# A change to a kernel

A Trainium2 kernel in raw Bass. Each change is traced through the code before it is run; then its result is given, and at the end why.

## The inputs

From the reference program:

~~~python
D_MODEL = 1024
BATCH = 1
SEQ = 1024
DEPTH = 1
DEC_BATCH = 8
DEC_SEQ = 8
PAST_LEN = 2048
PAGE_SIZE = 128
HEAD_DIM = 64
A_WIDTH = D_MODEL // 2
N_HEADS_A = A_WIDTH // HEAD_DIM
IDX_HEADS = 4
IDX_DIM = 64
IDX_SCALE = (IDX_HEADS * IDX_DIM) ** -0.5
ATT_SCALE = HEAD_DIM ** -0.5
TOPK_MAX = 256
Q_BLOCK = 128
REL_BUCKETS = 32
REL_MAX_DIST = 128
HEAD_B = 64
B_WIDTH = D_MODEL // 2
N_HEADS_B = B_WIDTH // HEAD_B
D_DECAY = 64
D_AAA = 64
D_GATE = 128
GN_EPS = 64e-5
D_FF = 4 * D_MODEL
RMS_EPS = 1e-6
RWKV_SPLIT = (B_WIDTH, D_DECAY, B_WIDTH, B_WIDTH, D_AAA, D_GATE)
RWKV_COLS = 3 * B_WIDTH + D_DECAY + D_AAA + D_GATE
RWKV_OFF = 3 * A_WIDTH + IDX_HEADS * IDX_DIM + IDX_DIM + IDX_HEADS
SPLIT_SIZES = (A_WIDTH, A_WIDTH, A_WIDTH, IDX_HEADS * IDX_DIM, IDX_DIM, IDX_HEADS, RWKV_COLS, D_MODEL, D_MODEL)
N_COLS = RWKV_OFF + RWKV_COLS + 2 * D_MODEL
kernel_name = 'hybrid_dsa_rwkv7_gated_step'
~~~

The reference program's inputs, by name, type and shape:

~~~text
x_prompt: float32 [1, 1024, 1024]
x_sample: float32 [8, 8, 1024]
cache_k: float32 [160, 128, 8, 64]
cache_v: float32 [160, 128, 8, 64]
cache_idx_k: float32 [160, 128, 64]
state_wkv: float32 [8, 8, 64, 64]
state_shift: float32 [8, 1024]
page_table: int32 [8, 16]
rel_bias: float32 [32, 8]
norm_mix: float32 [1024]
w_in: float32 [1024, 5700]
rwkv_mu: float32 [1792]
rwkv_w0: float32 [512]
rwkv_w2: float32 [64, 512]
rwkv_a0: float32 [512]
rwkv_a2: float32 [64, 512]
rwkv_g2: float32 [128, 512]
rwkv_k_k: float32 [512]
rwkv_k_a: float32 [512]
rwkv_r_k: float32 [8, 64]
rwkv_ln_w: float32 [512]
rwkv_ln_b: float32 [512]
w_branch_a: float32 [512, 1024]
w_branch_b: float32 [512, 1024]
w_out: float32 [1024, 1024]
norm_mlp: float32 [1024]
w_mlp_in: float32 [1024, 4096]
w_mlp_out: float32 [4096, 1024]
norm_final: float32 [1024]
~~~

## The kernel

This version passes the check below. Parts that the changes do not touch are left out, as marked.

~~~python
import itertools
from contextlib import ExitStack
import concourse.bass as bass
import numpy as np
from concourse import mybir
F32 = mybir.dt.float32
BF16 = mybir.dt.bfloat16
I32 = mybir.dt.int32
ALU = mybir.AluOpType
ACT = mybir.ActivationFunctionType
AX = mybir.AxisListType
ds = bass.ds
# ... lines 13 to 34 left out
class Prog:
# ... lines 36 to 46 left out
    def ps(self, name, shape, stack):
        return stack.enter_context(self.nc.psum_tensor(self._name(name), shape, F32))
# ... lines 49 to 70 left out
class Chain:
    def __init__(self, eng, sem):
        self.eng, self.sem, self.n, self.seen = eng, sem, 0, 0
    def mark(self, ins):
        self.n += 1
        ins.then_inc(self.sem, 1)
# ... lines 77 to 80 left out
    def done(self, ins):
        self.mark(ins)
        self.wait()
    def restart(self):
        assert self.seen == self.n, "wait before the loop, and at the end of its body"
# ... lines 86 to 121 left out
def load_and_norm(nc, p, x_prompt, x_sample, state_shift, gain, w_in):
# ... lines 123 to 127 left out
    xt = p.sb("xT", [128, 2, KO, 128], stack=own)
# ... lines 129 to 131 left out
    const_made, neg_made, g_in, eps_set, squared, rooted, chain, scaled, h_turned, h_kept, x_turned, x_kept = (p.sem("ln_" + n) for n in (
# ... lines 133 to 137 left out
    with own, nc.Block() as block:
        @block.sync
        def _(sp):
            for n in range(NI):
                if n >= RING:
                    sp.wait_ge(scaled, n - RING + 1)
                    sp.wait_ge(x_turned, n - RING + 1)
# ... lines 145 to 149 left out
            sp.wait_ge(x_turned, NI - RING + 1)
# ... lines 151 to 166 left out
        def _(pe):
            def turn_h(n):
                pe.wait_ge(scaled, n + 1)
                if n >= 2:
                    pe.wait_ge(h_kept, 2 * n - 2)
# ... lines 172 to 175 left out
            def turn_x(n):
                r = W[n] if n < NI else TS + NB
                pe.wait_ge(x_in[n % RING], 16 * (n // RING + 1) + (16 if n == NI else 0))
                if n >= 2:
                    pe.wait_ge(x_kept, 2 * n - 2)
# ... lines 181 to 183 left out
                ins.then_inc(x_turned, 1)
# ... lines 185 to 189 left out
        def _(act):
# ... lines 191 to 196 left out
            def keep_x(n):
                act.wait_ge(x_turned, n + 1)
                if n >= 2:
                    act.wait_ge(p.x_stored[n % 2], 16 * (n // 2))
                for half in range(2):
                    src = xp_[:, n % 2, half * 512:half * 512 + 512].rearrange("p (k t) -> p k t", k=4)
                    nc.scalar.copy(xt[:, n % 2, 4 * half:4 * half + 4, 0:W[n]], src[:, :, 0:W[n]]).then_inc(x_kept, 1)
                if n == NI:
                    src = xp_[:, n % 2, :].rearrange("p (k t) -> p k t", k=KO)[:, :, TS:TS + NB]
                    nc.scalar.copy(p.hT[:, :, NT:NTX], src).then_inc(x_kept, 1)
                act.wait_ge(x_kept, 2 * n + 2)
                act.dma_start(xt_d[:, :, n * 128:n * 128 + W[n]], xt[:, n % 2, :, 0:W[n]]).then_inc(p.x_stored[n % 2], 16)
# ... lines 209 to 217 left out
            act.wait_ge(x_kept, 2 * N + 1)
# ... lines 219 to 221 left out
        def _(dve):
# ... lines 223 to 231 left out
            def keep_h(n):
                dve.wait_ge(h_turned, n + 1)
                for half in range(2):
                    src = hp[:, n % 2, half * 512:half * 512 + 512].rearrange("p (k t) -> p k t", k=4)[:, :, 0:W[n]]
                    gains = g[:, 4 * half:4 * half + 4].rearrange("p (k o) -> p k o", o=1).to_broadcast([128, 4, W[n]])
                    V.tensor_tensor(p.hT[:, 4 * half:4 * half + 4, n * 128:n * 128 + W[n]], src, gains, ALU.mult)\
                        .then_inc(h_kept, 1)
# ... lines 239 to 244 left out
            dve.wait_ge(h_kept, 2 * N)
# ... lines 246 to 264 left out
def project_score_select(nc, p, w_in, rel_bias, one_hot, idxk_prompt, idxk_sample, cache_idx_k, page_table, shift_prompt,
# ... lines 266 to 299 left out
    B = p.ps("first_banks", [128, 8, 512], own)
# ... lines 301 to 306 left out
    S = {n: p.sem("ps_" + n) for n in names}
# ... lines 308 to 347 left out
    with own, nc.Block() as block:
        @block.sync
        def _(sp):
# ... lines 351 to 363 left out
            def once():
# ... lines 365 to 405 left out
                sp.dma_start(p.h_d.rearrange("k p t -> p k t"), p.hT[:, :, 0:NT]).then_inc(S["h_kept"], 16)
# ... lines 407 to 454 left out
            sp.wait_ge(S["h_kept"], 16)
# ... lines 456 to 613 left out
        def _(act):
            def keep():
                for n, (_, width, blk) in enumerate(blocks):
                    m_ = n - 5
                    for c, (t0, m) in enumerate(CHX):
# ... lines 619 to 631 left out
                        nc.scalar.copy(dst[:, t0:t0 + m], B[0:width, 6 + q % 2, 0:m]).then_inc(S["kept"], 1)
# ... lines 633 to 637 left out
            def keep_last():
                yield 10.5
                act.wait_ge(S["last_turned"], 1)
                nc.scalar.copy(last[:, :], B[0:1 + NB, 2:4, :].rearrange("p a c -> p (a c)")).then_inc(S["last_kept"], 1)
# ... lines 642 to 657 left out
            def keep_keys():
                for b in range(NB):
                    for half in range(2):
# ... lines 661 to 664 left out
                        nc.scalar.copy(kt[:, b % 2, half * 512:half * 512 + 512], B[:, half, :]).then_inc(S["kt_made"], 1)
# ... lines 666 to 672 left out
            def keep_pairs():
                for u in range(NPR):
                    for step in BY_ACT2:
                        for c in range(2):
# ... lines 677 to 686 left out
                            nc.scalar.copy(target(u, step, c), product(u, step, c)).then_inc(S["u_act"], 1)
# ... lines 688 to 702 left out
        def _(dve):
# ... lines 704 to 711 left out
            V.tensor_copy(rbb[:, :, :], rb[:, :].rearrange("p (h o) -> p h o", o=1).to_broadcast([BUCKETS, HA, 128]))\
# ... lines 713 to 724 left out
            for u, (i, h, c, n) in enumerate(units):
# ... lines 726 to 735 left out
                if h == IH - 1 and i < NI and c + n == (i + 1) * 128:
                    j, whole = SEARCHED.index(i), p.sc[:, S_OFF[i]:S_OFF[i] + (i + 1) * 128]
                    dve.wait_ge(S["added"], u + 1)
                    ch.mark(V.tensor_reduce(p.lo[:, j:j + 1], whole, AX.X, ALU.min))
# ... lines 740 to 743 left out
            for b in range(NB):
# ... lines 745 to 751 left out
                wt = qws[:, s, 32:64].rearrange("p (o c) -> p o c", o=1).to_broadcast([128, NPG // 2, 32])
# ... lines 753 to 766 left out
            ch.mark(V.tensor_reduce(p.lo[0:TS, j:j + 1], p.ss[0:TS, :], AX.X, ALU.min))
# ... lines 768 to 777 left out
            def rounds():
                for r in range(ROUNDS):
# ... lines 780 to 789 left out
                    ch.mark(V.tensor_scalar(up[:, :], cnt[:, :], float(TOPK), None, ALU.is_ge))
                    ch.done(V.tensor_scalar(down[:, :], cnt[:, :], float(TOPK), None, ALU.is_lt))
                    ch.mark(V.copy_predicated(p.lo[:, :], up[:, :], mid[:, :]))
                    ch.done(V.copy_predicated(p.hi[:, :], down[:, :], mid[:, :]))
            def finish():
                at = SELECT + ROUND * ROUNDS
                yield at
                for i in range(NI):
                    if i not in SEARCHED:
                        if i:
                            ch.mark(V.memset(p.mask[:, M_OFF[i]:M_OFF[i] + i * 128], 0.0))
                        ch.mark(V.tensor_copy(p.mask[:, M_OFF[i] + i * 128:M_OFF[i + 1]], p.neg_p[:, :]))
                for q, (j, m, x) in enumerate(tiles[-1:] + tiles[:-1]):
# ... lines 803 to 808 left out
                    ch.mark(V.scalar_tensor_tensor(out=t, in0=x, scalar=p.lo[0:m, j:j + 1], in1=a,
# ... lines 810 to 812 left out
                    ch.done(V.tensor_tensor_scan(r, t, zeros[0:m, 0:1].to_broadcast([m, n]), 0.0, ALU.add, ALU.add))
# ... lines 814 to 826 left out
            def add_pairs():
                for u in range(NPR):
                    for step in BY_DVE2:
                        for c in range(2):
# ... lines 831 to 833 left out
                            to = target(u, step, c)
                            V.tensor_tensor(to, to, product(u, step, c), ALU.add).then_inc(S["u_dve"], 1)
# ... lines 836 to 850 left out
            def weight_sums():
                for u in range(NPR):
# ... lines 853 to 858 left out
                    ch.mark(V.tensor_tensor(s2, s1, a11, ALU.subtract))
# ... lines 860 to 867 left out
SERIES, LV = 3, 2
def rwkv_constants():
# ... lines 870 to 878 left out
    eye = np.eye(128, dtype=np.float32)
    parts = {"tri": np.concatenate([half(strict), half(incl)] * 2, 1),
             "tri_s": np.concatenate([(a * same)[:, :TS] for a in (strict, incl, strict, incl)], 1),
             "within": quad(np.concatenate([strict.T[0:32, 0:32] * (s_ // 8 == t_ // 8)[0:32, 0:32],
                                            strict[0:32, 0:32] * (s_ // 8 == t_ // 8)[0:32, 0:32]], 1)),
             "lev": np.concatenate([quad(m[0:32, 0:32]) for m in lev[3:5]], 1), "eye32": quad(eye[0:32, 0:32]),
             "eye64": half(eye),
             "lev_s": np.concatenate([m[:, 0:TS] for m in lev[0:3]], 1), "lev0_T": lev[0].T[:, 0:TS].copy()}
# ... lines 887 to 904 left out
def rwkv(nc, p, a, wkv_prompt, wkv_sample, const_d):
# ... lines 906 to 911 left out
    def const(n):
        return cst[:, at[n][0]:at[n][1]]
# ... lines 914 to 932 left out
    xx = sb("X_XT_by_quads", [128, 2, 2, 8, 32])
    x, xt = xx[:, :, 0, :, :], xx[:, :, 1, :, :]
# ... lines 935 to 938 left out
    ent = wax[:, 1, 0, :, :].rearrange("p j c -> p (j c)").rearrange("p (a n c) -> p a n c", a=2, n=8)
    carried = sb("carry_and_gain_of_chunk", [128, 2, 8, 64])
    mi, nf = carried[:, 0, :, :], carried[:, 1, :, :]
    pm = carried[:, 0, :, :].rearrange("p n c -> p (n c)").rearrange("p (a n c) -> p a n c", a=2, n=8)
# ... lines 943 to 952 left out
    sg_ = xx.rearrange("p a b n c -> p (a b n c)")[0:TS, 0:1024].rearrange("p (h c) -> p h c", h=2)
    uvm = wax.rearrange("p a g j c -> p (a g j c)")[0:TS, :].rearrange("p (a h c) -> p a h c", a=2, h=2)
    eps_gn, warm = sb("eps_gn", [128, 1]), sb("sigmoid_of_eps", [128, HP])
    hc, gw = gate_sides(p)
    gr = sb("gate_rows", [128, 2, 384])
    B = p.ps("rwkv_banks", [128, 8, 512], own)
    GB, FB, SB, WXB, EB, TB, YB = 0, 1, 2, 3, 4, 6, 7
    AB, IB, SA = (2, 4, 2, 4), (7, 5), (3, 5)
    MADE = 2 + 2 * SERIES + 2 * LV + 2
    NU = 2 * KO * len(CH)
# ... lines 963 to 969 stand in the diff
             "pool", "dve", "gate_made", "gate_kept", "next_rows", "next_pages")
    S = {n: p.sem("rw_" + n) for n in names}
    gate_w, h_in = p.w_ready[0:2], p.w_ready[2:4]
    before = [16 * sum(len(parts) for parts, _, _ in projection_blocks(w_in)[0:DIRECT][n::W_SLOTS]) for n in range(W_SLOTS)]
    gate_out = [p.sem(f"rw_gate_out{b}") for b in range(2)]
    WHOLE = {"pe_za": (1, 2, 3), "pe_zb": (4, 5, 3), "pe_ss": (7, 1, 2), "gn_mean": (FB, YB, EB), "gn_var": (FB, YB, EB),
             "pe_g": (SB, WXB, 5), "pe_bon": ()}
    HS = [slice(64 * h, 64 * h + 64) for h in range(2)]
    Q = [slice(32 * q, 32 * q + 32) for q in range(4)]
    CROSS = ((0, 0), (1, 1), (0, 1), (1, 0))
# ... lines 980 to 986 left out
    def hop_at(i, s):
        return T * i + SERIES_AT + 6.0 * s
# ... lines 989 to 1001 left out
    for i_ in range(HP):
        slots += [(T * i_ + x_, 2) for x_ in (1.5, 4.5)]
        slots += [(hop_at(i_, s) + x_, n) for s in range(SERIES + 1) for x_, n in ((0.5, 3), (3.5, 2))]
        slots += [(level_at(i_, l) + x_, n) for l in range(LV) for x_, n in ((0.5, 1), (2.5, 2), (4.5, 2), (6.5, 1))]
# ... lines 1006 to 1012 left out
        done = len(gate_keys)
# ... lines 1014 to 1020 left out
    with own, nc.Block() as block:
# ... lines 1022 to 1097 left out
        def _(pe):
            MM = nc.tensor.matmul
            def gates():
                for q, key in enumerate(gate_keys):
# ... lines 1102 to 1104 left out
                    if k_ == 0:
# ... lines 1106 to 1110 left out
                        if n >= late:
                            pe.wait_ge(S["rows_kept"], 2 * NI * HP)
                            pe.wait_ge(S["av_kept"], 4 * HP)
# ... lines 1114 to 1189 left out
            def by_quad(bank, o, left, right, quads=range(4)):
                for n in range(8):
                    for q in quads:
                        ins = MM(B[Q[q], bank, o + n * 32:o + n * 32 + 32], left(n, q), right(n, q), start=True, stop=True)
                return ins
            def of(t, L):
                return lambda n, q: t[Q[q], L, n, :]
            def diagonal(L):
                return lambda n, q: aa[Q[q], 8 * L + n, 0, 32 * (q % 2):32 * (q % 2) + 32]
            def unfold(i, L):
                pe.wait_ge(S["a_kept"], i * 8 + 4 * L + 4)
# ... lines 1201 to 1221 stand in the diff
                    pe.wait_ge(S["h_kept"], i * 4 + 2 + L + 1)
                else:
                    pe.wait_ge(S["x_kept"], i * 2 * LV + 2 * (l - 1) + L + 1)
# ... lines 1225 to 1231 stand in the diff
                for n in range(8):
                    for e in range(2):
                        ins = MM(B[Q[2 * e + 1], IB[L], n * 32:n * 32 + 32], aa[Q[2 * e], 8 * L + n, 0, 32:64],
                                 x[Q[2 * e], L, n, :], start=True, stop=True)
                ins.then_inc(S["p_made"], 1)
            def last_x(i, L):
                pe.wait_ge(S["xw_kept"], i * 16 + 2 * L + 2)
                for n in range(8):
                    for e in range(2):
                        ins = MM(B[Q[2 * e], IB[L], n * 32:n * 32 + 32], pm[Q[2 * e + 1], L, n, :],
                                 xt[Q[2 * e + 1], L, n, :], start=True, stop=True)
                ins.then_inc(S["x_made"], 1)
            def turn(i, t):
                kt, bt, ar = kts[i % 2], bts[i % 2], ars[i % 2]
                if t:
                    pe.wait_ge(S["rows_kept"], i * 2 * NI + 2 * t)
                    if t in (4, 6):
                        pe.wait_ge(S["av_kept"], i * 4 + (2 if t == 4 else 3))
                else:
                    pe.wait_ge(S["v_mixed"], i + 1)
# ... lines 1252 to 1258 left out
                ins.then_inc(S["turned"], 1)
            def weigh_values(i, g):
                pe.wait_ge(S["rows_kept"], i * 2 * NI + max(8, 4 * g + 4))
                if g:
                    pe.wait_ge(S["av_kept"], i * 4 + g)
# ... lines 1264 to 1268 left out
                ins.then_inc(S["av_made"], 1)
            def invert(i, g):
                pe.wait_ge(S["av_kept"], i * 4 + g + 1)
                if g:
                    pe.wait_ge(S["wx_kept"], i * 4 + g)
                if g % 2 == 0:
                    pe.wait_ge(S["xw_kept"], i * 16 + 3 * g + 10)
# ... lines 1276 to 1281 left out
                ins.then_inc(S["wx_made"], 1)
            def ends(i, g):
                pe.wait_ge(S["wx_kept"], i * 4 + g + 1)
                if g:
                    pe.wait_ge(S["y0_kept"], i * 4 + g)
                else:
                    pe.wait_ge(S["xw_kept"], i * 16 + 16)
# ... lines 1289 to 1330 left out
            def sample(i, step):
                kt, bt, ar = kts[i % 2], bts[i % 2], ars[i % 2]
                if step == 0:
                    pe.wait_ge(S["rows_kept"], i * 2 * NI + 2 * NI)
                    pe.wait_ge(S["av_kept"], i * 4 + 4)
# ... lines 1336 to 1338 left out
                    pe.wait_ge(S["wx_kept"], i * 4 + 4)
# ... lines 1340 to 1408 left out
            def rounds():
                for i in range(HP):
# ... lines 1411 to 1413 left out
                    for s in range(SERIES + 1):
                        for L in range(2):
                            yield hop_at(i, s) + 3.0 * L
# ... lines 1417 to 1420 left out
                        if s:
                            yield hop_at(i, s) + 3.2
                            turn(i, s - 1)
                    for l in range(LV):
# ... lines 1425 to 1480 left out
        def _(act):
# ... lines 1482 to 1507 left out
            def shifted(x_, to, mu):
                xs_, ts_ = (y_[:, TP:NT].rearrange("p (b t) -> p b t", b=NB) for y_ in (x_, to))
                nc.scalar.mul(to[:, 1:TP], x_[:, 0:TP - 1], mu).then_inc(S["shifted"], 1)
                nc.scalar.mul(ts_[:, :, 1:ST], xs_[:, :, 0:ST - 1], mu).then_inc(S["shifted"], 1)
                nc.scalar.mul(ts_[:, :, 0], x_[:, NT:NTX], mu).then_inc(S["shifted"], 1)
# ... lines 1513 to 1526 left out
            def keys():
                for i in range(HP):
                    yield prelude_at(i, 10.0, 0.5)
                    act.wait_ge(S["raw_k"], i * 16 + 16)
                    if i:
                        act.wait_ge(S["v_mixed"], i)
                    shifted(raw[1], c2, vec[:, i, 8:9])
# ... lines 1534 to 1536 left out
                    if i == 0:
                        yield prelude_at(i, 0.0, 3.8)
                        act.wait_ge(S["raw_r"], 16)
                        shifted(raw[0], c, vec[:, i, 7:8])
                    for c_, (t0, w) in enumerate(CH):
                        yield prelude_at(i, 25.0 + 0.7 * c_, 7.0 + 0.7 * c_)
                        act.wait_ge(S["pe_ss"], i * 3 + c_ + 1)
                        nc.scalar.copy(kn[:, t0:t0 + w], B[:, beside("pe_ss", i)[c_], 0:w]).then_inc(S["act_ss"], 1)
# ... lines 1545 to 1547 left out
                    if i:
                        yield prelude_at(i, 28.0)
                        act.wait_ge(S["raw_r"], i * 16 + 16)
                        shifted(raw[0], c, vec[:, i, 7:8])
# ... lines 1552 to 1564 left out
                    shifted(raw[2], c2, vec[:, i, 9:10])
            def normalise():
                for i in range(HP):
# ... lines 1568 to 1571 left out
                    for c_, (t0, w) in enumerate(CH):
                        yield norm_at(i, 14.0 + 0.7 * c_)
                        act.wait_ge(S["gn_var"], i * 3 + c_ + 1)
                        nc.scalar.copy(nrm[:, t0:t0 + w], B[:, beside("gn_var", i)[c_], 0:w]).then_inc(S["gn_kept"], 1)
# ... lines 1576 to 1579 left out
            def keep_rows(i, t):
                act.wait_ge(S["turned"], i * NI + t + 1)
                if t >= 4:
                    act.wait_ge(S["e_made"], i * 4 + t // 2 - 1)
                nc.scalar.copy(rows[:, t % 4, :, :].rearrange("p a c -> p (a c)"), B[:, TB, 0:384])\
                    .then_inc(S["rows_kept"], 1)
                if t >= 4:
                    act.wait_ge(S["wx_made"], i * 4 + t // 2 - 1)
                nc.scalar.copy(wa[:, (t // 2) % 2, 2 * (t % 2):2 * (t % 2) + 2, 64:128],
                               B[:, TB, 384:512].rearrange("p (h c) -> p h c", h=2)).then_inc(S["rows_kept"], 1)
            def keep_values(i, g):
                act.wait_ge(S["av_made"], i * 4 + g + 1)
                src = B[:, TB, 0:256].rearrange("p (j c) -> p j c", j=4)
# ... lines 1593 to 1599 stand in the diff
                    nc.scalar.copy(pm[Q[2 * e + 1], L, :, :],
                                   B[Q[2 * e + 1], IB[L], 0:256].rearrange("p (n c) -> p n c", n=8))\
                        .then_inc(S["xw_kept"], 1)
            def assemble(i, L):
                for q in range(4):
                    nc.scalar.copy(xw[Q[q], 8 * L:8 * L + 8, 32 * (q % 2):32 * (q % 2) + 32], xt[Q[q], L, :, :])\
                        .then_inc(S["xw_kept"], 1)
                act.wait_ge(S["x_made"], i * (2 * LV + 2) + 2 * LV + L + 1)
                for e in range(2):
                    nc.scalar.copy(xw[Q[2 * e], 8 * L:8 * L + 8, 32:64],
                                   B[Q[2 * e], IB[L], 0:256].rearrange("p (n c) -> p n c", n=8))\
                        .then_inc(S["xw_kept"], 1)
            def keep_inverted(i, g):
                act.wait_ge(S["wx_made"], i * 4 + g + 1)
                if g >= 2:
                    act.wait_ge(S["e_made"], i * 4 + g - 1)
                nc.scalar.copy(wx[:, g % 2, :, :].rearrange("p j c -> p (j c)"), B[:, WXB, :]).then_inc(S["wx_kept"], 1)
            def keep_y(i, g):
# ... lines 1618 to 1622 left out
                nc.scalar.copy(dst, src).then_inc(S["y0_kept"], 1)
            def rounds():
                for i in range(HP):
                    for s in range(SERIES):
                        for L in range(2):
                            if s != 1:
                                yield hop_at(i, s + 1) + 3.0 * L + 1.0
                                keep_hop(i, L, s)
                        yield hop_at(i, s + 1) + 4.2
                        keep_rows(i, s)
                    for l in range(LV):
# ... lines 1634 to 1662 left out
                    nc.scalar.copy(kbv[:, :, :].rearrange("p a c -> p (a c)"), B[0:TS, TB, 0:384]).then_inc(S["s_rows"], 1)
                    yield sample_at(i, 2) + 0.5
                    act.wait_ge(S["ss_turned"], i + 1)
                    nc.scalar.copy(sst[:, :, :].rearrange("p b v -> p (b v)"), B[:, TB, :]).then_inc(S["ss_kept"], 1)
# ... lines 1667 to 1670 left out
                    nc.scalar.copy(so[:, :], B[0:64, SB, 128:256]).then_inc(S["so_kept"], 1)
                    yield sample_at(i, 6) + 0.5
                    act.wait_ge(S["s_um"], i + 1)
                    nc.scalar.copy(us[:, :, :].rearrange("p h v -> p (h v)"), B[0:TS, 4, 256:384]).then_inc(S["s_uk"], 1)
                    yield sample_at(i, 7) + 1.0
                    act.wait_ge(S["s_ym"], i + 1)
                    nc.scalar.copy(y[:, TP:NT], B[:, 5, 0:TS]).then_inc(S["s_yk"], 1)
                    yield sample_at(i, 8) + 1.0
                    act.wait_ge(S["s_ot"], i + 1)
                    for b in range(2):
                        nc.scalar.copy(sn[:, 4 * b:4 * b + 4, :].rearrange("p b c -> p (b c)"), B[0:64, SA[b], :])\
# ... lines 1682 to 1687 left out
        def _(dve):
            V = nc.vector
            ch = Chain(dve, S["dve"])
            def mixed(x_, part, rest, parts):
                dve.wait_ge(S["shifted"], parts)
                ch.mark(V.tensor_scalar(x_[:, 0:1], x_[:, 0:1], rest, None, ALU.mult))
                return V.scalar_tensor_tensor(out=x_[:, 1:NT], in0=x_[:, 1:NT], scalar=rest, in1=part[:, 1:NT], op0=ALU.mult,
                                              op1=ALU.add)
            def invert_in_place(t, i, at_, sem):
                for n in range(4):
# ... lines 1698 to 1701 left out
                    ch.mark(V.reciprocal(cols, cols))
            def prelude():
                for i in range(HP):
# ... lines 1705 to 1716 left out
                    ch.done(V.tensor_tensor_scan(c[:, :], const("reset"), lw[:, :], 0.0, ALU.mult, ALU.add))
# ... lines 1718 to 1721 left out
                    ch.done(V.tensor_tensor(cp, cp, mm[:, :].rearrange("p (t o) -> p t o", o=1)
                                            .to_broadcast([128, NC, CK]), ALU.subtract))
                    ch.mark(V.tensor_tensor(fa[:, 0:NC - 1], cp[:, 0:NC - 1, CK - 1], mm[:, 1:NC], ALU.add))
                    ch.mark(V.tensor_copy(fa[:, NC - 1:NC], c[:, TP - 1:TP]))
                    ch.mark(V.tensor_copy(fa[:, NC:NC + NB], c[:, TP + ST - 1:NT:ST]))
# ... lines 1727 to 1746 left out
                    ch.mark(V.scalar_tensor_tensor(out=ar[:, 0, :], in0=kk[:, :], scalar=-1.0, in1=e2[:, :], op0=ALU.mult,
                                                   op1=ALU.mult))
                    yield prelude_at(i, 67.0)
                    ch.mark(V.tensor_tensor(ar[:, 1, :], r, e1[:, :], ALU.mult))
                    yield prelude_at(i, 70.0)
                    ch.mark(V.tensor_tensor(kt[:, :], kn[:, :], e3[:, :], ALU.mult))
# ... lines 1753 to 1758 left out
                    mixed(raw[2], c2, vs[:, 13:14], 9 * i + 9).then_inc(S["v_mixed"], 1)
                    ch.wait()
            def bonuses():
                for i in range(HP):
                    bon = bons[i % 2]
                    for c_, (t0, w) in enumerate(CH):
                        yield bonus_at(i, 1.0 + 0.7 * c_)
                        if c_ == 0:
                            dve.wait_ge(S["v_mixed"], i + 1)
# ... lines 1768 to 1770 left out
            def keep_products(i, g):
                dve.wait_ge(S["a_made"], i * 4 + g + 1)
                tri = const("tri").rearrange("p (o c) -> p o c", o=1).to_broadcast([128, 2, 256])
                for h in range(2):
                    V.tensor_tensor(aa[:, 4 * g + h:4 * g + 4:2, :, :].rearrange("p t a c -> p t (a c)"),
                                    B[:, AB[g] + h, :].rearrange("p (t c) -> p t c", t=2), tri, ALU.mult)\
                        .then_inc(S["a_kept"], 1)
            def each_chunk(m):
                return m.rearrange("p (o c) -> p o c", o=1).to_broadcast([128, 8, 32])
            def quads(b, o):
                return B[:, b, o:o + 256].rearrange("p (n c) -> p n c", n=8)
            def keep_unfolded(i, L):
                if L == 0 and i:
                    dve.wait_ge(S["e_made"], i * 4)
# ... lines 1785 to 1794 stand in the diff
                V.tensor_tensor(ent[:, L, :, :], ent[:, L, :, :], quads(IB[L], 256), ALU.add).then_inc(S["n_kept"], 1)
            def keep_p(i, L, l):
                dve.wait_ge(S["p_made"], i * MADE + 8 + 2 * l + L + 1)
                V.tensor_tensor(pm[:, L, :, :], quads(IB[L], 0), each_chunk(const("lev")[:, l * 32:l * 32 + 32]), ALU.mult)\
# ... lines 1799 to 1813 stand in the diff
                cs, to = slice(4 * g, 4 * g + 4), slice(4 * (g % 2), 4 * (g % 2) + 4)
                def bank(kind):
                    return B[:, EB:EB + 2, kind * 128:kind * 128 + 128].rearrange("p e (t c) -> p e t c", t=2)
                eye = const("eye64").rearrange("p (o u c) -> p o u c", o=1, u=1).to_broadcast([128, 2, 2, 64])
                fac = f[:, cs].rearrange("p (t e o) -> p e t o", t=2, o=1).to_broadcast([128, 2, 2, 64])
                tok, col = slice(g * 256, g * 256 + 256), slice((g % 2) * 256, (g % 2) * 256 + 256)
                V.tensor_tensor(nf[:, to, :].rearrange("p (t e) c -> p e t c", t=2), bank(2), fac, ALU.mult)\
                    .then_inc(S["nf_kept"], 1)
                V.tensor_tensor(mi[:, to, :].rearrange("p (t e) c -> p e t c", t=2), bank(0), eye, ALU.add)\
                    .then_inc(S["mi_kept"], 1)
                V.tensor_tensor(rp[:, col].rearrange("p (t e c) -> p e t c", t=2, e=2), bank(1),
# ... lines 1825 to 1840 left out
            def sample(i, step):
                f = fs[i % 2]
                batch = const("batch")[0:TS, :]
                def wide(n, l=0):
                    return const(n)[0:TS, l * TS:l * TS + TS].rearrange("p (o c) -> p o c", o=1)\
                        .to_broadcast([TS, 2, TS])
                eye = p.ident[0:TS, 0:TS].rearrange("p (o c) -> p o c", o=1).to_broadcast([TS, 2, TS])
                both = slice(SA[0], SA[1] + 1, 2)
                if step == 0:
                    dve.wait_ge(S["s_am"], i + 1)
                    tri = const("tri_s")[0:TS, :].rearrange("p (o c) -> p o c", o=1).to_broadcast([TS, 2, 4 * TS])
                    ch.mark(V.tensor_tensor(aas[:, :, :, :].rearrange("p h a c -> p h (a c)"), B[0:TS, both, 0:256], tri,
                                            ALU.mult))
                    ch.done(V.tensor_tensor(xss[:, :, 0, :], B[0:TS, both, 256:320], wide("lev_s"), ALU.mult))
                    ch.mark(V.tensor_tensor(xss[:, :, 1, :], aas[:, :, 0, :], wide("lev0_T"), ALU.mult))
                    ch.done(V.tensor_tensor(xss[:, :, 0, :], xss[:, :, 0, :], eye, ALU.add))
                    V.tensor_tensor(xss[:, :, 1, :], xss[:, :, 1, :], eye, ALU.add).then_inc(S["s_ak"], 1)
# ... lines 1858 to 1867 left out
                elif step == 5:
                    dve.wait_ge(S["s_gm"], i + 1)
                    for h in range(2):
                        ch.mark(V.tensor_tensor(sg_[:, h, :], B[0:TS, SA[h], :], batch, ALU.mult))
                    ch.wait()
                    for h in range(2):
                        ch.mark(V.tensor_reduce(gs[:, h, :], sg_[:, h, :].rearrange("p (b v) -> p v b", b=NB), AX.X,
# ... lines 1875 to 1880 left out
                    for h in range(2):
                        ch.mark(V.tensor_tensor(uvm[:, 1, h, :].rearrange("p (b v) -> p b v", b=NB), b3,
                                                kbv[:, 2, HS[h]].rearrange("p (o v) -> p o v", o=1)
                                                .to_broadcast([TS, NB, 64]), ALU.mult))
                elif step == 6:
                    b3 = batch.rearrange("p (b v) -> p b v", b=NB)
                    dve.wait_ge(S["s_uk"], i + 1)
                    for h in range(2):
                        ins = V.tensor_tensor(uvm[:, 0, h, :].rearrange("p (b v) -> p b v", b=NB), b3,
                                              us[:, h, :].rearrange("p (o v) -> p o v", o=1)
                                              .to_broadcast([TS, NB, 64]), ALU.mult)
                    ins.then_inc(S["s_uvm"], 1)
                elif step == 7:
# ... lines 1894 to 1897 left out
                    V.tensor_tensor(sst[:, :, :], sst[:, :, :], f[:, NC:NC + NB].rearrange("p (b o) -> p b o", o=1)
                                    .to_broadcast([128, NB, 64]), ALU.mult).then_inc(S["s_sk"], 1)
# ... lines 1900 to 1920 left out
                    for c_, (t0, w) in enumerate(CH):
                        yield norm_at(i, 33.0 + 0.7 * c_)
                        dve.wait_ge(S["pe_g"], i * 3 + c_ + 1)
                        V.tensor_tensor(y[:, t0:t0 + w], y[:, t0:t0 + w], B[:, beside("pe_g", i)[c_], 0:w], ALU.mult)\
                            .then_inc(S["round_made"], 1)
            def rounds():
                for i in range(HP):
                    for g in range(4):
                        yield T * i + 1.2 + 1.3 * g
                        keep_products(i, g)
                    for L in range(2):
# ... lines 1932 to 1939 stand in the diff
                            yield at_ + 1.0 + 2.0 * L
                            keep_p(i, L, l)
                        for L in range(2):
                            yield at_ + 5.0 + 2.0 * L
                            keep_x(i, L, l)
                    for g in range(4):
                        at_ = group_at(i, g)
                        if g:
                            yield at_ + 1.5
                            keep_state(i, 4 * g - 4)
# ... lines 1950 to 1980 left out
P_BEFORE = [sum(len(c) for c in P_CHUNKS[:t]) for t in range(NI + 1)]
P_STEP = [sum(s + 2 for s in range(t)) for t in range(NI + 1)]
def attention(nc, p, k_prompt, v_prompt, k_sample, v_sample, cache_k, cache_v, page_table):
# ... lines 1984 to 2012 left out
    L = p.ps("logits_ps", [128, 2, 512], own)
# ... lines 2014 to 2022 left out
    NTURN, NP, NCH = len(turns), len(turns) - 6, P_BEFORE[NI]
    names = ("bias_in", "near_in", "near_zero", "in_q", "in_k", "in_v", "scaled", "chunk_made", "chunk_kept", "kept", "mixed",
             "exped", "turned", "turn_kept", "diag", "out_made", "out_kept", "rows_out", "dve",
# ... lines 2026 to 2028 left out
    S = {n: p.sem("at_" + n) for n in names}
# ... lines 2030 to 2032 left out
    bank = {}
# ... lines 2034 to 2041 left out
    with own, nc.Block() as block:
        @block.sync
        def _(sp):
            pages = {}
            def prompt():
                for i in range(HP):
                    if i:
                        yield 2.11 * i - 0.5
                        sp.wait_ge(S["turned"], (i - 1) * NTURN + 3)
# ... lines 2051 to 2127 left out
        def _(pe):
# ... lines 2129 to 2138 left out
            def logits(G, n):
# ... lines 2140 to 2145 left out
                Q = i * NCH + P_BEFORE[t] + n
                if Q:
                    pe.wait_ge(S["chunk_kept"], 2 * Q)
# ... lines 2149 to 2151 left out
            def turn_probs(G, h, g):
                i, t = divmod(G, NI)
                pe.wait_ge(S["exped"], 2 * G + h + 1)
                to = take_turn(i, ("p", t, h, g))
                for j in range(4 * g, min(4 * g + 4, t + 1)):
                    ins = nc.tensor.transpose(to[:, (j % 4) * 128:(j % 4) * 128 + 128],
                                              lg[:, (2 * G + h) % 4, j * 128:j * 128 + 128], p.ident[:, :])
                ins.then_inc(S["turned"], 1)
# ... lines 2160 to 2174 left out
            def prompt():
                for i in range(HP):
                    for m, (name, rows) in enumerate((("v", v), ("k", k))):
                        for g in range(3):
# ... lines 2179 to 2181 left out
                            to = take_turn(i, (name, g))
                            for j in range(4 * g, min(4 * g + 4, NI + 1)):
                                w = 128 if j < NI else TS
                                ins = nc.tensor.transpose(to[0:w, (j % 4) * 128:(j % 4) * 128 + 128],
                                                          rows[:, j * 128:j * 128 + w], p.ident[:, :])
                            ins.then_inc(S["turned"], 1)
# ... lines 2188 to 2207 left out
            def turn_keys(b, j, c):
                J = b * NQ + j
# ... lines 2210 to 2213 left out
                to = take(("keys", J, c), S["kt_act" if c % 2 else "kt_dve"], 2 * J + c // 2 + 1)
# ... lines 2215 to 2218 left out
            def scores(b, j):
                J = b * NQ + j
# ... lines 2221 to 2224 left out
                to = take(("scores", b, j), S["masked"], J + 1)
# ... lines 2226 to 2228 left out
            def scores_new(b):
                if b == 0:
                    pe.wait_ge(S["new_k"], 16)
                to = take(("new", b), S["masked_new"], b + 1)
# ... lines 2233 to 2235 left out
            def turn_sample_probs(b, q_):
                pe.wait_ge(S["s_exped"], b + 1)
                to = take(("probs", b, q_), *((S["p_act"], 2 * b + q_ // 2 + 1) if q_ % 2 else
# ... lines 2239 to 2267 left out
            def new_values():
                yield 0.62
                pe.wait_ge(S["new_v"], 16)
                to = take("values", S["vn_made"], 1)
# ... lines 2272 to 2300 left out
        def _(act):
            act.dma_start(p.near[:, :, :], bass.AP(p.bias_d.tensor, 127, [[NW - 1, 128], [head, HA], [1, 256]]))\
                .then_inc(S["near_in"], 16)
            def keep_turned(i, key):
                n = i * NTURN + number[key]
                act.wait_ge(S["turned"], n + 1)
# ... lines 2307 to 2323 left out
                nc.scalar.copy(dst, src).then_inc(S["turn_kept"], 1)
# ... lines 2325 to 2354 left out
            def keep_keys():
                for J in range(NB * NQ):
                    b, j = divmod(J, NQ)
                    for c in (1, 3):
# ... lines 2359 to 2362 left out
                        nc.scalar.copy(ktb[:, J % 2, c, :], R[:, bank["keys", J, c], :]).then_inc(S["kt_act"], 1)
            def probs():
# ... lines 2365 to 2367 left out
                nc.scalar.copy(vn[0:TS, :], R[0:TS, bank["values"], :]).then_inc(S["vn_made"], 1)
# ... lines 2369 to 2388 left out
        def _(dve):
# ... lines 2390 to 2399 left out
            def keep_chunk(G, n, h):
# ... lines 2401 to 2403 left out
                Q = i * NCH + P_BEFORE[t] + n
                dve.wait_ge(S["chunk_made"], 2 * Q + h + 1)
                dve.wait_ge(S["mixed"], u + 1)
                if n == 0 and u >= 4:
                    i_, t_ = divmod(G - 2, NI)
                    dve.wait_ge(S["turned"], i_ * NTURN + number[("p", t_, h, (t_ + 4) // 4 - 1)] + 1)
# ... lines 2410 to 2422 left out
                dve.wait_ge(S["chunk_kept"], 2 * Q + h + 1)
# ... lines 2424 to 2472 left out
            def mask(b, j):
                J = b * NQ + j
# ... lines 2475 to 2534 left out
                        V.tensor_copy(p.att_t[HS[h], :, TP + b * ST:TP + b * ST + ST], src).then_inc(S["done"], 1)
# ... lines 2536 to 2538 left out
class Halves:
# ... lines 2540 to 2577 left out
        V = self.nc.vector
# ... lines 2579 to 2584 left out
    def multiply(self, pe, u, right, before=None):
# ... lines 2586 to 2616 left out
    def keep_by_act(self, act, u, rows, steps=BY_ACT):
        for step in steps:
            for c in range(2):
                self.nc.scalar.copy(self.target(step, rows, c), self.out(act, u, step, c)).then_inc(self.by_act, 1)
    def add_by_dve(self, dve, u, step, rows):
        for c in range(2):
# ... lines 2623 to 2625 left out
            to = self.target(step, rows, c)
            self.nc.vector.tensor_tensor(to, to, ps, ALU.add).then_inc(self.by_dve, 1)
# ... lines 2628 to 2881 left out
def norm_rows_out(nc, p, x, gain, y_prompt, y_sample):
# ... lines 2883 to 2889 left out
    gain_in, eps_set, turned, squared, rooted, chain, kept = (
        p.sem("yo_" + n) for n in ("gain_in", "eps_set", "turned", "squared", "rooted", "chain", "kept"))
# ... lines 2892 to 2896 left out
    with own, nc.Block() as block:
# ... lines 2898 to 2902 left out
        def _(pe):
            for n in range(N):
# ... lines 2905 to 2909 left out
                ins.then_inc(turned, 1)
        @block.scalar
        def _(act):
            def square(n):
                act.wait_ge(turned, n + 1)
# ... lines 2915 to 3016 left out
~~~

## The check

Each version is built for the chip and then run in the instruction-level simulator with its race detector on. The run must end, and the outputs must be finite and agree with the reference within bounds. A version can fail by a data race, a semaphore race, a deadlock, NaN or inf, wrong values, a read of memory that it has not written, or a refusal by the build. The simulator fills memory that was never written with NaN and refuses most reads of bytes that still belong to an earlier tile.

## Change 1, to the kernel above

~~~diff
--- before.py
+++ after.py
@@ -963,7 +963,7 @@
     names = ("raw_r", "raw_k", "raw_v", "state_in", "out_p", "out_s", "rw_out", "pe_za", "act_za", "pe_zb", "act_zb", "pe_g",
              "c_ready", "act_exp", "act_sq", "pe_ss", "act_ss", "act_nrm", "k_made", "pe_bon", "bon_done", "tilde",
              "round_made", "gn_mean", "gn_sub", "gn_sq", "gn_var", "gn_kept", "gn_root", "a_made", "a_kept", "n_kept", "h_kept", "p_made", "p_kept",
-             "x_made", "x_kept", "shifted", "v_mixed", "xw_kept", "turned", "rows_kept", "av_made", "av_kept", "wx_made", "wx_kept",
+             "x_made", "x_kept", "x_turned", "shifted", "v_mixed", "xw_kept", "turned", "rows_kept", "av_made", "av_kept", "wx_made", "wx_kept",
              "e_made", "rp_kept", "mi_kept", "nf_kept", "y0_kept", "s_made", "s_kept", "y1_made", "y1_kept", "so_made",
              "so_kept", "s_turned", "s_rows", "s_am", "s_ak", "s_pm", "s_pk", "s_xm", "s_xk", "ss_turned", "ss_kept", "s_gm",
              "s_gk", "s_um", "s_uk", "s_uvm", "s_sm", "s_ym", "s_yk", "s_ya", "s_sk", "s_ot", "s_ok", "once_in", "lora_in",
@@ -1201,21 +1201,19 @@
                 if i and L == 0:
                     pe.wait_ge(S["y1_kept"], i * 2)
                 eye = lambda n, q: const("eye32")[Q[q], :]
-                by_quad(IB[L], 0, diagonal(L), eye)
                 by_quad(IB[L], 256, eye, diagonal(L)).then_inc(S["p_made"], 1)
             def hop(i, L, s):
                 if s == 0:
                     pe.wait_ge(S["n_kept"], i * 4 + L + 1)
-                    by_quad(IB[L], 0, of(xt, L), of(x, L))
-                    ins = by_quad(IB[L], 256, of(x, L), of(xt, L))
+                    ins = by_quad(IB[L], 0, of(xt, L), of(x, L))
                 elif s == 1:
                     pe.wait_ge(S["h_kept"], i * 4 + L + 1)
+                    pe.wait_ge(S["x_turned"], i * 4 + L + 1)
                     by_quad(IB[L], 0, of(xt, L), of(x, L))
                     ins = by_quad(IB[L], 256, of(x, L), of(ent, L))
                 else:
                     pe.wait_ge(S["n_kept"], i * 4 + 2 + L + 1)
-                    by_quad(IB[L], 0, of(ent, L), of(pm, L))
-                    ins = by_quad(IB[L], 256, of(pm, L), of(ent, L))
+                    ins = by_quad(IB[L], 0, of(ent, L), of(pm, L))
                 ins.then_inc(S["p_made"], 1)
             def level_p(i, L, l):
                 if l == 0:
@@ -1225,7 +1223,8 @@
                 by_quad(IB[L], 0, diagonal(L), of(x, L)).then_inc(S["p_made"], 1)
             def level_x(i, L, l):
                 pe.wait_ge(S["p_kept"], i * 2 * LV + 2 * l + L + 1)
-                by_quad(IB[L], 0, of(xt, L), of(pm, L), range(0, 4, 1 if l < LV - 1 else 2))
+                if l == 0:
+                    pe.wait_ge(S["x_turned"], i * 4 + 2 + L + 1)
                 by_quad(IB[L], 256, of(pm, L), of(xt, L)).then_inc(S["x_made"], 1)
             def last_p(i, L):
                 pe.wait_ge(S["x_kept"], i * 2 * LV + 2 * (LV - 1) + L + 1)
@@ -1593,7 +1592,7 @@
                 nc.scalar.copy(wa[:, g % 2, :, 0:64], src).then_inc(S["av_kept"], 1)
             def keep_hop(i, L, s):
                 act.wait_ge(S["p_made"], i * MADE + 2 + 2 * s + L + 1)
-                nc.scalar.copy(xx[:, L, :, :, :].rearrange("p a n c -> p (a n c)"), B[:, IB[L], :]).then_inc(S["h_kept"], 1)
+                nc.scalar.copy(x[:, L, :, :].rearrange("p n c -> p (n c)"), B[:, IB[L], 0:256]).then_inc(S["h_kept"], 1)
             def keep_last_p(i, L):
                 act.wait_ge(S["p_made"], i * MADE + MADE - 2 + L + 1)
                 for e in range(2):
@@ -1785,10 +1784,12 @@
                     dve.wait_ge(S["s_sm"], i)
                     dve.wait_ge(S["s_made"], i * (NC - 1))
                 dve.wait_ge(S["p_made"], i * MADE + L + 1)
-                within = const("within").rearrange("p (a o c) -> p a o c", a=2, o=1).to_broadcast([128, 2, 8, 32])
-                ch.done(V.tensor_tensor(xx[:, L, :, :, :], B[:, IB[L], :].rearrange("p (a n c) -> p a n c", a=2, n=8), within,
-                                        ALU.mult))
+                ch.done(V.tensor_tensor(xt[:, L, :, :], quads(IB[L], 256), each_chunk(const("within")[:, 32:64]), ALU.mult))
+                ch.mark(V.transpose(x[:, L, :, :].rearrange("p n c -> p (n c)"), xt[:, L, :, :].rearrange("p n c -> p (n c)")))
                 V.tensor_tensor(ent[:, L, :, :], xt[:, L, :, :], each_chunk(const("eye32")), ALU.add).then_inc(S["n_kept"], 1)
+            def turn_hop(i, L, s):
+                dve.wait_ge(S["p_made"], i * MADE + 2 + 2 * s + L + 1)
+                V.transpose(xt[:, L, :, :].rearrange("p n c -> p (n c)"), B[:, IB[L], 0:256]).then_inc(S["x_turned"], 1)
             def keep_fourth(i, L):
                 dve.wait_ge(S["p_made"], i * MADE + 4 + L + 1)
                 ch.done(V.tensor_tensor(pm[:, L, :, :], quads(IB[L], 0), each_chunk(const("eye32")), ALU.add))
@@ -1799,15 +1800,9 @@
                     .then_inc(S["p_kept"], 1)
             def keep_x(i, L, l):
                 dve.wait_ge(S["x_made"], i * (2 * LV + 2) + 2 * l + L + 1)
-                if l < LV - 1:
-                    to = xx[:, L, :, :, :].rearrange("p a n c -> p (a n c)")
-                    V.tensor_tensor(to, to, B[:, IB[L], :], ALU.add).then_inc(S["x_kept"], 1)
-                else:
-                    for e in range(2):
-                        q = Q[2 * e]
-                        ch.mark(V.tensor_tensor(x[q, L, :, :], x[q, L, :, :],
-                                                B[q, IB[L], 0:256].rearrange("p (n c) -> p n c", n=8), ALU.add))
-                    V.tensor_tensor(xt[:, L, :, :], xt[:, L, :, :], quads(IB[L], 256), ALU.add).then_inc(S["x_kept"], 1)
+                ch.done(V.tensor_tensor(xt[:, L, :, :], xt[:, L, :, :], quads(IB[L], 256), ALU.add))
+                V.transpose(x[:, L, :, :].rearrange("p n c -> p (n c)"), xt[:, L, :, :].rearrange("p n c -> p (n c)"))\
+                    .then_inc(S["x_kept"], 1)
             def keep_ends(i, g):
                 f, ar = fs[i % 2], ars[i % 2]
                 dve.wait_ge(S["e_made"], i * 4 + g + 1)
@@ -1932,8 +1927,14 @@
                         yield hop_at(i, 0) + 3.0 * L + 1.0
                         keep_unfolded(i, L)
                     for L in range(2):
+                        yield hop_at(i, 1) + 3.0 * L + 1.0
+                        turn_hop(i, L, 0)
+                    for L in range(2):
                         yield hop_at(i, 2) + 3.0 * L + 1.0
                         keep_fourth(i, L)
+                    for L in range(2):
+                        yield hop_at(i, 3) + 3.0 * L + 1.0
+                        turn_hop(i, L, 2)
                     for l in range(LV):
                         at_ = level_at(i, l)
                         for L in range(2):
~~~

### Trace

1. The diff, hunk by hunk.
 - Names: adds semaphore "x_turned" (`rw_x_turned`).
 - `unfold`: drops the matmuls into columns 0:256 of bank `IB[L]`, keeps 256:512 and its `p_made`.
 - `hop`: s=0 and s=2 write only 0:256. s=1 gains a wait on `x_turned` at i*4+L+1.
 - `level_x`: drops the 0:256 product. For l=0 it waits on `x_turned` at i*4+2+L+1.
 - `keep_hop` (ACT): copies only 0:256 into `x`.
 - `keep_unfolded` (DVE): masks `xt`, transposes it into `x`. New `turn_hop` (DVE) transposes bank `IB[L]` 0:256 into `xt` and increments `x_turned`.
 - `keep_x`: adds into `xt`, then transposes it into `x`.
 - DVE `rounds`: runs `turn_hop` for s=0 after `keep_unfolded`, and for s=2 after `keep_fourth`.

2. Names and counts. `IB = (7, 5)`, so L=0 is bank 7 and L=1 is bank 5. The two loops of `turn_hop` give four increments per i, all by DVE, in the order s=0 L=0, s=0 L=1, s=2 L=0, s=2 L=1. The waits are 1 and 2 in hop 1, 3 and 4 in `level_x`, plus 4i. For i=0 these match; for i=1 they are 5 to 8, and for the last i, HP-1, they are 4(HP-1)+1 to 4(HP-1)+4. `p_made` still receives one increment per `unfold` and per `hop`, so `MADE` holds. One incrementer and monotone waits close the semaphore question.

3. Does the unfolded pair keep its value? The matmul gives left.T @ right, so columns 256 hold the diagonal block and the dropped half held its transpose. The mask `within` has the strict.T block first and the strict block at 32:64, so `const("within")[:, 32:64]` is the right half for `xt`. `x` is then `xt` transposed per block. The Trainium skill states that the VectorE transpose treats each 32×32 block by itself; `x[:, L, :, :]` flattened is 128 by 256, four quadrants by eight blocks, which is exactly the (q, n) grid. The values agree.

4. Is `x` complete when hop 0 reads it? PE waits on `n_kept`, incremented by the `ent` add issued after the transpose on DVE. The transpose only has a `ch.mark`. The VectorE queue is strict FIFO by the Trainium skill, and the page on that engine adds that a next operation starts when the pipe empties. The former `keep_x` signalled in the same shape, with two marked writes of `x` before the signalling `xt` add. The read of `xt` by the transpose itself follows a `ch.done`. No fault appears here.

5. Hop 0, i=0, L=0. PE writes bank 7 0:256 = x squared and raises `p_made` to 3. ACT `keep_hop(0,0,0)` waits for 3 and copies to `x`; DVE `turn_hop(0,0,0)` waits for 3 and transposes into `xt`. Both destinations were last read by the matmul that raised `p_made`, so the overwrites are safe. PE hop 1 rewrites bank 7 only after `h_kept` ≥ 1 and `x_turned` ≥ 1, so both readers are ordered before it. The two reads of bank 7 by ACT and DVE are not ordered with each other. The Trainium skill counts a ScalarE read with a VectorE read of one bank and quadrant as a collision, so this is already a suspect pair; whether the simulator reports read against read is not printed.

6. Hop 1 leaves x to the fourth in 0:256 and the `ent` product in 256:512. `keep_fourth` alone reads them and raises `n_kept`. Hop 2 waits on `n_kept` 2+L+1, reads `ent` and `pm`, and writes 0:256. Closed by that wait.

7. After hop 2, i=0, L=0. `p_made` reaches 2+4+0+1 = 7. ACT `keep_hop(0,0,2)` copies bank 7 0:256 into `x` and raises `h_kept` to 3. DVE `turn_hop(0,0,2)` reads the same bytes of bank 7 into `xt` and raises `x_turned` to 3. The next user of bank 7 is `level_p(0,0,0)`. Its lines are printed whole:
 - for l==0, `pe.wait_ge(S["h_kept"], i * 4 + 2 + L + 1)`, here 3
 - then `by_quad(IB[L], 0, diagonal(L), of(x, L))`.
 Does any wait make PE hold until DVE has read bank 7? `h_kept` comes from ACT only. The wait on `x_turned` ≥ 3 stands in `level_x`, after this write has been issued and behind `p_kept`.

8. Could an indirect order exist? PE between hop 2 and `level_p` issues `turn(i, 2)`, whose printed wait is on `rows_kept`, incremented by ACT. The printed ACT `rounds` in that stretch run `keep_hop` and `keep_rows`, which wait on PE's `p_made`, `turned` and, for t ≥ 4, other PE counts, never on `x_turned`. Some PE slots of other generators are left out; nothing printed there waits on DVE past `turn_hop`. `keep_p` follows `turn_hop` on DVE, but waits for the `p_made` of `level_p` itself, so it comes too late to order that write. So the PE write of bank 7, 0:256, and the DVE read of the same bytes are unordered. In the old code the sole reader was ACT, covered by `h_kept`. The same holds for L=1, where `level_p` waits `h_kept` ≥ 4 and `turn_hop(0,1,2)` reads bank 5, and again for every later i.

9. Remaining places. `level_x` at l=0 waits for `x_turned` before reading `xt`. `keep_x` finishes the `xt` add by `ch.done` before transposing, and increments `x_kept` on the transpose, which `level_p` and `last_p` wait on. At l=LV-1=1, `x` is now written on all quads; `last_p` reads only the even ones, so the extra writes do no harm. The wait in `turn_hop` itself closes no cycle, since it is on `p_made`, which precedes it.

10. Weighing. The arithmetic and counts hold. The missing order between `turn_hop(i, L, 2)` and `level_p(i, L, 0)` is in the printed lines for every i and both L, with the ACT and DVE reads of one bank as a second unordered pair. Any race detector that follows semaphores should meet this before values matter. The expected outcome is a data race on a PSUM bank.

Verdict before the run: it fails with a data race (chance of passing: 6 in 100).

### Result

The version failed with a data race.

~~~text
PsumBankConflict: PSUM bank conflict (core 0): DVE READ(rwkv_banks) and the earlier Activation READ(rwkv_banks) both use PSUM bank 7, partitions 0-31, and nothing orders them: the earlier instruction is Activation instruction #438 and engine DVE is only synchronized with Activation instructions through #434.
Prior Instruction I-11773 : ACT TensorCopy wait:S[rw_p_made]>=3 out=[dt.float32@X_XT_by_quads_set:[[1024, 128], [1, 256]]] in=[dt.float32@rwkv_banks_set+3584:[[4096, 128], [1, 256]]]  update:S[rw_h_kept]++1
Current Instruction I-12681 : DVE StreamTranspose wait:S[rw_p_made]>=3 out=[dt.float32@X_XT_by_quads_set+256:[[1024, 128], [1, 256]]] in=[dt.float32@rwkv_banks_set+3584:[[4096, 128], [1, 256]]]  update:S[rw_x_turned]++1
~~~

## Trying a fix

Step 5 named this pair: `keep_hop` (ACT, `rw_p_made` >= 3, `rw_h_kept`) and `turn_hop` (DVE, `rw_p_made` >= 3, `rw_x_turned`) read bank 7 unordered. Reading `x` after `h_kept` removes DVE's bank read, which also cures the pair of steps 7 and 8.

~~~diff
--- before.py
+++ after.py
@@ -1790,5 +1790,7 @@
             def turn_hop(i, L, s):
                 dve.wait_ge(S["p_made"], i * MADE + 2 + 2 * s + L + 1)
-                V.transpose(xt[:, L, :, :].rearrange("p n c -> p (n c)"), B[:, IB[L], 0:256]).then_inc(S["x_turned"], 1)
+                dve.wait_ge(S["h_kept"], i * 4 + s + L + 1)
+                V.transpose(xt[:, L, :, :].rearrange("p n c -> p (n c)"), x[:, L, :, :].rearrange("p n c -> p (n c)"))\
+                    .then_inc(S["x_turned"], 1)
             def keep_fourth(i, L):
                 dve.wait_ge(S["p_made"], i * MADE + 4 + L + 1)
~~~

ACT alone now reads the hop's square, so `h_kept` again covers `level_p`. `h_kept` rises four times per i, in the order s=0, s=2, each with L=0, 1, so `i * 4 + s + L + 1` names the right copy. `x` is next overwritten only behind PE waits on `x_turned`. New risks are a DVE stall on ACT that closes a wait cycle through left-out slots, and an unseen fault in the transposes; both look small. Chance of passing: 82 in 100.

The patched version passed the check.

The run confirms that, with the new wait and SBUF source, the check finds no fault; it does not test the pair of steps 7 and 8 alone, and the patched version was not run on a chip. The patch cures the fault. The `p_made` wait left in `turn_hop` adds no order, since ACT passes it before raising `h_kept`. Given up is only that DVE's transpose can overlap ACT's copy. The words "the hop's square" fit hop 0 alone: after hop 2, the case that `level_p` follows, the bank holds the product of `ent` and `pm`, and the order through `h_kept` is the same.

## Why change 1 failed

The Trainium skill's PSUM page decides the case: accesses by two engines to one bank and quadrant must be ordered, reads against reads included. Before the change, `keep_hop` alone read the bank after hops 0 and 2, and `keep_fourth` alone after hop 1, so no second reader needed ordering.

The outputs would be at risk on a chip too: the skill measured ScalarE-read with VectorE-read collisions raising `PSUM_COLLISION`, with mostly wrong data when they overlap. Both reads are released by one increment, so they can overlap. This kernel was not run on a chip.

The trace in hindsight. The forecast before the run was right. Step 5 holds the reported pair; it left open whether the checker objects to reads, and the message settles that it does. Steps 7 and 10 put another pair first, the DVE read after hop 2 against the write of `level_p`. That pair is unordered in the printed lines, but the run stopped earlier, so it was not tested; the patched version lacks it, since `turn_hop` no longer reads the bank. Step 4's reason is weaker than it reads: the VectorE page also says that an instruction that is not held starts before the pipe empties, and that the drain is not a data-visibility fence. The pass supports the checker accepting step 4's marked transpose before `n_kept`. Step 8 rested partly on left-out PE and ACT slots.

To carry over. When a change gives a PSUM bank a second reader on another engine in the same quadrant, check that semaphores, directly or through a chain, order the two reads with each other, and that the next write there is ordered after both; waiting on the same producer orders neither.
